# A change to a kernel

A Trainium2 kernel in raw Bass. Each change is traced through the code before it is run; then its result is given, and at the end why.

## The inputs

From the reference program:

~~~python
D_MODEL = 1024
BATCH = 1
SEQ = 128
DEPTH = 1
DEC_BATCH = 1
DEC_SEQ = 256
PAST_LEN = 128
GRID_W = 64
N_HEADS = 8
Q_LORA = 512
KV_LORA = 256
QK_NOPE = 64
QK_ROPE = 32
V_HEAD = 64
QK_HEAD = QK_NOPE + QK_ROPE
ATTN_SCALE = QK_HEAD ** -0.5
ROPE_BASE = 10000.0
Q_BLOCK = 128
FN_GROUPS = 4
FN_GROUP_W = 128
FN_WIDTH = FN_GROUPS * FN_GROUP_W
N_GROUPS = 4
EXPERTS_PER_GROUP = 4
N_EXPERTS = N_GROUPS * EXPERTS_PER_GROUP
TOP_K_EXPERTS = 2
D_EXPERT = 512
EPS = 1e-6
IN_WIDTH = Q_LORA + KV_LORA + QK_ROPE + FN_WIDTH + 2 * D_MODEL
IN_OFFSETS = (Q_LORA, Q_LORA + KV_LORA, Q_LORA + KV_LORA + QK_ROPE, Q_LORA + KV_LORA + QK_ROPE + FN_WIDTH, Q_LORA + KV_LORA + QK_ROPE + FN_WIDTH + D_MODEL)
kernel_name = "hybrid_mla_fnet_hmoe_diffusion_step"
~~~

The reference program's inputs, by name, type and shape:

~~~text
x_prompt: float32 [1, 128, 1024]
x_sample: float32 [1, 256, 1024]
cache_ckv: float32 [1, 1, 128, 256]
cache_kpe: float32 [1, 1, 128, 32]
c: float32 [1, 1024]
c_ctx: float32 [1024]
w_mod: float32 [1, 1024, 6144]
b_mod: float32 [1, 6144]
norm1_g: float32 [1, 1024]
w_in: float32 [1, 1024, 3360]
q_a_norm_g: float32 [1, 512]
w_q_b: float32 [1, 512, 768]
kv_a_norm_g: float32 [1, 256]
w_kv_b: float32 [1, 256, 1024]
q_norm_g: float32 [1, 96]
k_norm_g: float32 [1, 96]
w_attn_o: float32 [1, 512, 1024]
w_fnet: float32 [1, 512, 1024]
w_out: float32 [1, 1024, 1024]
norm2_g: float32 [1, 1024]
w_router_group: float32 [1, 1024, 4]
b_router_group: float32 [1, 4]
w_router_expert: float32 [1, 1024, 16]
b_router_expert: float32 [1, 16]
w_exp_gate: float32 [1, 16, 1024, 512]
w_exp_up: float32 [1, 16, 1024, 512]
w_exp_down: float32 [1, 16, 512, 1024]
~~~

## The kernel

This version passes the check below. Parts that the changes do not touch are left out, as marked.

~~~python
from contextlib import ExitStack
import numpy as np
import concourse.bass as bass
from concourse import mybir
F32 = mybir.dt.float32
I32 = mybir.dt.int32
ALU = mybir.AluOpType
ACT = mybir.ActivationFunctionType
AX = mybir.AxisListType
P = 128
D = 1024
KC = D // P
NT = 3
NTOK = NT * P
Q_LORA, KV_LORA, ROPE, NOPE, VH, H = 512, 256, 32, 64, 64, 8
QKH = NOPE + ROPE
FNW, FG = 512, 4
TOKW = Q_LORA + KV_LORA + ROPE + FNW
GATE0 = TOKW
GRID_W = 64
NG, EPG = 4, 4
NE = NG * EPG
DE = 512
EPS = 1e-6
SCALE = QKH ** -0.5
SLOTS = 64
MAX_TILES = NTOK // SLOTS
ALL_TILES = NE + 2 * NTOK // SLOTS
SLOT_ROWS = -(-(ALL_TILES + 1) * SLOTS // P) * P
CUT = 704
PIECE = 4096
TOKK = 5
RING1 = 4
ESLOTS = 3
C_ID, C_ONE, C_TRI, C_FS, C_SL, C_SC = 0, 128, 256, 384, 512, 1536
C_RC, C_RS, C_DESC, C_STEP, C_EARLIER = 1792, 1824, 1856, 1872, 1878
NCON = 2134
def constants():
# ... lines 39 to 61 left out
    t[:, C_DESC:C_DESC + 16] = np.tile(np.arange(4, 0, -1), 4)[None, :]
    return t.astype(np.float32)
class Steps:
    def __init__(self, sem, names):
        self.sem, self.names, self.count = sem, names, 0
        self.value = {n: i + 1 for i, n in enumerate(names)}
        assert len(self.value) == len(names)
    def at(self, name):
        return self.sem, self.value[name]
    def mark(self, name):
        assert self.names[self.count] == name, (name, self.names[self.count])
        self.count += 1
        return self.sem, 1
PARTS = {"g": 2, "mod": 4}
FILL = [("g", 13), ("g", 14), ("g", 15), ("mod", 1, 0), ("mod", 1, 1), ("g", 12), ("g", 8), ("mod", 1, 2), ("g", 9), ("mod", 1, 3),
        ("g", 10), ("g", 11), ("g", 4), ("mod", 2, 0), ("g", 5), ("mod", 2, 1), ("g", 6), ("g", 7),
        ("g", 0), ("mod", 2, 2), ("g", 1), ("mod", 2, 3), ("g", 2), ("g", 3)]
FILL = [x for f in FILL for x in ([(f[0], f[1], 0), (f[0], f[1], 1)] if len(f) == 2 else [f])]
EARLY_BANK = {13: 5, 14: 6, 15: 0}
EARLY = 6
UNITS = [(h, t) for h in range(H) for t in range(NT)]
AT = [[FILL[n] for n in range(EARLY, len(FILL)) if (n - EARLY) * len(UNITS) // (len(FILL) - EARLY) == u] for u in range(len(UNITS))]
def ends(u):
    return [(k, c) for k, c, part in AT[u] if part == PARTS[k] - 1]
MIDDLE = [("tok", 0), ("T", "c"), ("tok", 1), ("T", 0), ("tok", 2), ("G", 13), ("KV", "c"), ("T", 1), ("G", 14), ("FA", 0), ("FA", 1),
          ("KV", 0), ("XK", "c"), ("QB", 0), ("T", 2), ("FA", 2), ("XK", 0), ("KV", 1), ("FA", 3), ("XQ", 0),
          ("QB", 1), ("XK", 1), ("KV", 2), ("FB", 0), ("XQ", 1), ("QB", 2), ("XK", 2), ("FB", 1), ("G", 15), ("XQ", 2)]
ROW = {"c": 3, 0: 0, 1: 1, 2: 2}
KSLOT = {"c": 0, 1: 1, 2: 2, 0: 3}
DVE_MIDDLE = [("tok", 0), ("T", "c"), ("tok", 1), ("T", 0), ("tok", 2), ("kh", "c"), ("T", 1), ("kn", "c"),
              ("kh", 0), ("kn", 0), ("T", 2), ("qn", 0), ("kh", 1), ("kn", 1), ("qn", 1), ("kh", 2), ("kn", 2), ("qn", 2)]
ACT_MIDDLE = [("tok", 0), ("tok", 1), ("tok", 2), ("vv", "c"), ("rk", "c"), ("ge", 13), ("ge", 14), ("fA", 0), ("fA", 1), ("vv", 0), ("rk", 0),
# ... lines 94 to 111 left out
def dve_order():
# ... lines 113 to 126 left out
    for t in range(NT):
        s += [f"{w} {t} {half}" for w in ("x1", "h2") for half in range(2)]
    return s + ["masks", "slots", "tab"]
def act_order():
    s = ["exp c", "rsx", *(f"hT {t}" for t in range(NT))]
# ... lines 132 to 141 left out
    for t in range(NT):
        s += [f"rs2 {t}"]
        if t:
            s.append(f"h2T {t - 1}")
    return s + ["h2T 2", "weights"]
def program(nc, a):
    ctx = ExitStack()
    with ctx:
        def sb(name, shape, dt=F32):
            return ctx.enter_context(nc.sbuf_tensor(name, shape, dt))
        def sem(name):
            return ctx.enter_context(nc.semaphore(name))
# ... lines 154 to 159 left out
        small = sb("small", [P, 726])
        tab = sb("tab", [1, 67], I32)
        sidx = sb("sidx", [P, 6], I32)
        ident, ones = con[:, C_ID:C_ID + P], con[:, C_ONE:C_ONE + P]
        tri, steps6 = con[:, C_TRI:C_TRI + P], con[:, C_STEP:C_STEP + 6]
        earlier = con[:, C_EARLIER:C_EARLIER + NE * NE].rearrange("p (n k) -> p n k", n=NE)
        dft_c, dft_s = con[:, C_SC:C_SC + P], con[:, C_FS:C_FS + P]
        def piece(n):
            return big[:, n * PIECE:(n + 1) * PIECE]
        wqb = x_sb[:, :, :].rearrange("p a b -> p (a b)").rearrange("p (k n) -> p k n", k=4)
        vv = work[:, 0:2048].rearrange("p (s n) -> p s n", s=4)
# ... lines 171 to 207 left out
        ybuf = big[:, 3 * PIECE:3 * PIECE + 6144].rearrange("p (t c n) -> p t c n", t=NT, c=2)
        xg = work[:, 0:3072].rearrange("p (s j n) -> p s j n", s=ESLOTS, j=2)
        xeT = work[:, 3072:3584].rearrange("p (i g s) -> p i g s", i=4, g=2)
        eg = work[:, 3584:3840]
# ... lines 212 to 215 left out
        def take(n):
            v = small[:, off[0]:off[0] + n]
            off[0] += n
            return v
        kvg, qng, kng, rb = take(256), take(96), take(96), take(20)
        g1T, qgT, shT, a1T = take(8), take(4), take(16), take(16)
# ... lines 222 to 232 left out
        def rtake(n, pat=None, **kw):
            v = work[:, ro[0]:ro[0] + n]
            ro[0] += n
            return v.rearrange(pat, **kw) if pat else v
        lg = rtake(60, "p (t n) -> p t n", t=NT)
        rm, rsum, gp, rm1, rm2, rd, rr = (rtake(3) for _ in range(7))
# ... lines 239 to 241 left out
        MM = MMf[:, 0:48].rearrange("p (t n) -> p t n", t=NT)
        slot = rtake(48, "p (t n) -> p t n", t=NT)
        M12 = rtake(96, "p (c t n) -> p c t n", c=2, t=NT)
        over = rtake(NE * 6, "p (e k) -> p e k", e=NE)
        before = rtake(NE * NE, "p (e k) -> p e k", e=NE)
        nt3, cum = rtake(48, "p (v n) -> p v n", v=3), rtake(51, "p (v n) -> p v n", v=3)
        B = [ctx.enter_context(nc.psum_tensor(f"bank{i}", [P, 512], F32)) for i in range(8)]
        modd = nc.dram_tensor("mod_rows", (2, 4096), F32, kind="Internal").ap()
        slots = nc.dram_tensor("slots", (SLOT_ROWS, D), F32, kind="Internal").ap()
        pe_done, v_done, a_done = sem("pe_done"), sem("dve_done"), sem("act_done")
        PE = Steps(pe_done, pe_steps())
        V = Steps(v_done, dve_order())
        A = Steps(a_done, act_order())
# ... lines 255 to 261 left out
        d_dn = [sem(f"d_dn{s}") for s in range(ESLOTS)]
        d_scat, d_xmore, d_ymore = map(sem, ("d_scatter", "d_xg_more", "d_y_more"))
        d_xg = [sem(f"d_xg{s}") for s in range(ESLOTS)]
        d_y0 = [sem(f"d_y_slot{s}") for s in range(ESLOTS)]
        d_gath = [sem(f"d_gather{t}") for t in range(NT)]
        all_stored = sem("all_stored")
        t_g, t_u, t_xeTp, t_xeTs = map(sem, ("t_gate", "t_up", "t_xeT_psum", "t_xeT_sbuf"))
        t_exp, t_act, t_aTp, t_aTs, t_y, t_ye = map(sem, ("t_exp", "t_act", "t_actT_psum", "t_actT_sbuf", "t_down", "t_y_sbuf"))
        fin, fin_pool, weighted, summed, gated = map(sem, ("y_ready", "y_ready_pool", "y_weighted", "y_summed", "y_gated"))
# ... lines 271 to 273 left out
        ring, n = {}, 0
        order = [("mod0", q) for q in range(4)] + [("tokw", 1), ("gate", 0), ("mod1", 0), ("mod1", 1), ("gate", 1), ("mod1", 2),
                                                   ("mod1", 3), ("gate", 2), ("mod2", 0), ("mod2", 1), ("gate", 3), ("mod2", 2),
                                                   ("mod2", 3), ("attn_o", 0), ("out", 0), ("out", 1)]
        for n, key in enumerate(order):
            ring[key] = (n % RING1, n // RING1 + 1)
        def arrived(eng, key):
            s, k = ring[key]
            eng.wait_ge(d_ring[s], 16 * k)
        def rpiece(key, width):
            s = ring[key][0]
            return big[:, s * PIECE:s * PIECE + (PIECE // width) * width].rearrange("p (k n) -> p k n", n=width)
        used = {("mod0", q): "mod0" for q in range(4)}
        used[("tokw", 1)] = "tok 2"
        GCH = {0: [12, 13, 14, 15], 1: [8, 9, 10, 11], 2: [4, 5, 6, 7], 3: [0, 1, 2, 3]}
        used |= {("gate", q): "fill g %d" % [f[1] for f in FILL if f[0] == "g" and f[1] in GCH[q]][-1] for q in range(4)}
        fills_done, last = {}, None
        for k, c, part in reversed(FILL[EARLY:]):
            if part == PARTS[k] - 1:
                last = "fill %s %d" % (k, c)
            if k == "mod":
                used[(f"mod{c}", part)] = last
        def routed(eng, e):
            return (eng.value_load(tab[0:1, bass.ds(16 + e, 1)], min_val=0, max_val=ALL_TILES),
                    eng.value_load(tab[0:1, bass.ds(e, 1)], min_val=1, max_val=MAX_TILES))
        block = ctx.enter_context(nc.Block())
        @block.sync
        def _(sp):
# ... lines 302 to 304 left out
            sp.dma_start(vrow[24:28, :], a["q_a_norm_g"].rearrange("b (k n) -> (b k) n", n=P)).then_inc(d_vec, 16)
            sp.dma_start(con[:, 0:128], a["const_table"][:, 0:128]).then_inc(d_con, 16)
            sp.dma_start(x_sb[:, 0, :], a["x_prompt"][0]).then_inc(d_x[0], 16)
            for q in range(4):
# ... lines 309 to 317 left out
            sp.dma_start(rb[:, 0:4], a["b_router_group"].to_broadcast([P, NG])).then_inc(d_small, 16)
            sp.dma_start(rb[:, 4:20], a["b_router_expert"].to_broadcast([P, NE])).then_inc(d_small, 16)
            sp.dma_start(ckv[:, 3, :], a["cache_ckv"][0, 0]).then_inc(d_cache, 16)
            sp.dma_start(kpe[:, 3, :], a["cache_kpe"][0, 0]).then_inc(d_cache, 16)
# ... lines 322 to 344 left out
            wd = a["w_exp_down"][0].rearrange("e (k p) n -> p e k n", p=P)
            def load_gate(e, s):
                sp.dma_start(piece(3 * s).rearrange("p (k n) -> p k n", n=DE), wg[:, e]).then_inc(d_gu[s], 16)
            def load_up(e, s):
                sp.dma_start(piece(3 * s + 1).rearrange("p (k n) -> p k n", n=DE), wu[:, e]).then_inc(d_gu[s], 16)
            def load_down(e, s):
                sp.dma_start(piece(3 * s + 2).rearrange("p (k n) -> p k n", n=D), wd[:, e]).then_inc(d_dn[s], 16)
# ... lines 352 to 354 left out
            load(("gate", 0))
            sp.dma_start(con[:, 128:NCON], a["const_table"][:, 128:NCON]).then_inc(d_con2, 16)
            sp.wait_ge(*PE.at("xT2"))
            sp.dma_start(wqb, a["w_q_b"][0].rearrange("(k p) n -> p k n", p=P)).then_inc(d_qb, 16)
# ... lines 359 to 373 left out
            for key in order[14:17]:
                load(key)
            sp.wait_ge(*V.at("modrow 2"))
            for r in range(2):
                sp.dma_start(modd[r, 2048:4096].rearrange("(g n) -> g n", g=4), modrow[r:r + 97:32, :]).then_inc(d_mod2, 16)
            sp.wait_ge(*PE.at("fill mod 2"))
            load(order[17])
            load_gate(0, 0)
            for key in order[18:20]:
                load(key)
            sp.wait_ge(*PE.at("AF 7"))
            sp.dma_start(x_sb[:, 0, :], a["x_prompt"][0]).then_inc(d_xre, 16)
            sp.dma_start(x_sb[:, 1:3, :], a["x_sample"][0].rearrange("(t p) n -> p t n", p=P)).then_inc(d_xre, 16)
            sp.wait_ge(*V.at("u 7"))
            sp.wait_ge(d_mod1, 32)
            sp.wait_ge(d_mod2, 32)
            for v in range(3):
                for r in range(2):
                    sp.dma_start(bc[:, v, r, :], modd[r:r + 1, v * D:(v + 1) * D].to_broadcast([P, D])).then_inc(d_bc, 16)
            sp.dma_start(g2b, a["norm2_g"].to_broadcast([P, D])).then_inc(d_bc, 16)
            sp.dma_start(wr[:, :, 0:NG], a["w_router_group"][0].rearrange("(k p) n -> p k n", p=P)).then_inc(d_bc, 16)
            sp.dma_start(wr[:, :, NG:NG + NE], a["w_router_expert"][0].rearrange("(k p) n -> p k n", p=P)).then_inc(d_bc, 16)
            load_up(0, 0)
            load_up(1, 1)
            sp.wait_ge(*PE.at("out 2 1"))
            load_down(0, 0)
            load_gate(1, 1)
            sp.wait_ge(*V.at("h2 2 1"))
            load_down(1, 1)
            load_gate(2, 2)
            def load_rows(e, s):
                first = sp.value_load(tab[0:1, bass.ds(16 + e, 1)], min_val=0, max_val=ALL_TILES - 1)
                row = sp.snap(first * SLOTS)
                for g in range(2):
                    sp.dma_start(xg[SLOTS * g:SLOTS * (g + 1), s], slots[bass.ds(row, 2 * SLOTS), g * 512:(g + 1) * 512].rearrange(
                        "(j p) n -> p j n", j=2)).then_inc(d_xg[s], 16)
            sp.wait_ge(d_scat, 6 * 16)
            sp.wait_ge(*V.at("tab"))
            for s in range(ESLOTS):
                load_rows(s, s)
            sp.wait_ge(*PE.at("router 2"))
            load_up(2, 2)
            load_down(2, 2)
            def store(T2, tile, buf, done):
                row = sp.snap(tile * SLOTS)
                sp.wait_ge(t_ye, T2)
                for g in range(2):
                    sp.dma_start(slots[bass.ds(row, SLOTS), g * 512:(g + 1) * 512], ye[SLOTS * g:SLOTS * (g + 1), buf, :]).then_inc(done, 16)
            def results(e, s):
                first, tiles = routed(sp, e)
                def at(j):
                    t = nc.s_assert_within(sp.snap(first + j), 0, ALL_TILES - 1, skip_runtime_bounds_check_because=
                                           "16 experts' counts, 768 in all, are at most 28 tiles")
                    return sp.snap(t + 2), t
                store(*at(0), s, d_y0[s])
                with sp.If(tiles > 1):
                    store(*at(1), ESLOTS, d_ymore)
                    with sp.If(tiles > 2):
                        with sp.Fori(2, tiles) as j:
                            T2, t = at(j)
                            row = sp.snap(t * SLOTS)
                            for g in range(2):
                                sp.dma_start(xg[SLOTS * g:SLOTS * (g + 1), s, 1, :], slots[bass.ds(row, SLOTS), g * 512:(g + 1) * 512]).then_inc(d_xmore, 16)
                            store(T2, t, ESLOTS, d_ymore)
            def expert(e, s):
                results(e, s)
                load_gate(e + ESLOTS, s)
                load_up(e + ESLOTS, s)
                load_rows(e + ESLOTS, s)
                load_down(e + ESLOTS, s)
            with sp.Fori(0, (NE - ESLOTS) // ESLOTS) as g:
                for s in range(ESLOTS):
                    expert(g * ESLOTS + s, s)
            expert(NE - ESLOTS - 1, (NE - ESLOTS - 1) % ESLOTS)
            results(NE - 3, (NE - 3) % ESLOTS)
            for r in range(2):
                sp.dma_start(g5[:, r, :], modd[r:r + 1, 3 * D:4 * D].to_broadcast([P, D])).then_inc(d_g5, 16)
            results(NE - 2, (NE - 2) % ESLOTS)
            results(NE - 1, (NE - 1) % ESLOTS)
            for t in range(NT):
                sp.wait_ge(fin, t + 1)
                sp.wait_ge(fin_pool, t + 1)
                dst = a["y_prompt"][0] if t == 0 else a["y_sample"][0, (t - 1) * P:t * P, :]
                sp.dma_start(dst, x_sb[:, t, :]).then_inc(d_out, 16)
            sp.wait_ge(d_out, 16 * NT)
            sp.wait_ge(d_outc, 32)
        @block.gpsimd
        def _(pool):
            nc.gpsimd.memset(c32, 0.0).then_inc(zero_done, 1)
            nc.gpsimd.memset(bmod, 0.0).then_inc(zero_done, 1)
            nc.gpsimd.memset(epsc, EPS).then_inc(zero_done, 1)
            nc.gpsimd.memset(yTt[:, 0:D], 0.0).then_inc(zero_done, 1)
            pool.wait_ge(*V.at("slots"))
            for s in range(ESLOTS):
                pool.wait_ge(d_y0[s], 16)
            pool.wait_ge(d_ymore, 16)
            for t in range(NT):
                for c in range(2):
                    nc.gpsimd.indirect_dma_start(slots, bass.IndirectOffsetOnAxis(ap=sidx[:, 2 * t + c:2 * t + c + 1], axis=0),
                                                 h2[:, t, :], None).then_inc(d_scat, 16)
            pool.wait_ge(all_stored, 1)
            for t in range(NT):
                for c in range(2):
                    nc.gpsimd.indirect_dma_start(ybuf[:, t, c, :], None, slots,
                                                 bass.IndirectOffsetOnAxis(ap=sidx[:, 2 * t + c:2 * t + c + 1], axis=0)).then_inc(d_gath[t], 16)
            pool.wait_ge(d_g5, 32)
            for t in range(NT):
                y0 = ybuf[:, t, 0, CUT:D]
                pool.wait_ge(summed, t + 1)
# ... lines 483 to 486 left out
        def _(pe):
# ... lines 488 to 498 left out
            def modulation(j, bank, quarters=range(4)):
                for q in quarters:
                    arrived(pe, (f"mod{j}", q))
                    for k in (2 * q, 2 * q + 1):
                        for g in range(4):
                            i = mm(bank[32 * g:32 * g + 32, :], (c32_late if j else c32)[:, k, :],
                                   rpiece((f"mod{j}", q), 2048)[:, k % 2, 512 * g:512 * g + 512], start=(k == 0), stop=(k == KC - 1))
                return i
            pe.wait_ge(*V.at("vec out"))
            modulation(0, B[7]).then_inc(*PE.mark("mod0"))
# ... lines 509 to 576 left out
            def heads_T(src, step):
                for h in range(H):
                    i = tr(B[5 + h // 4][0:QKH, (h % 4) * P:(h % 4 + 1) * P], src[:, h, :], ident)
                i.then_inc(*PE.mark(step))
            last_x = []
            def xk(r):
                pe.wait_ge(*V.at(f"kn {r}"))
                pe.wait_ge(*A.at(last_x[-1] if last_x else "fA 1"))
                heads_T(kh, f"XK {r}")
                last_x.append(f"kT {r}")
            def xq(t):
                pe.wait_ge(*V.at(f"qn {t}"))
                pe.wait_ge(*A.at(last_x[-1]))
                heads_T(qh, f"XQ {t}")
                last_x.append(f"qT {t}")
# ... lines 592 to 606 left out
            def fourier_ch(part):
                if part == 0:
                    pe.wait_ge(*A.at("fA 3"))
                    for pair in range(2):
                        b = (B[7], B[0])[pair]
                        mm(b[:, :], dft_c, fA[:, 2 * pair:2 * pair + 2, 0:256], start=True, stop=False)
                        i = mm(b[:, :], dft_s, fA[:, 2 * pair:2 * pair + 2, 256:512], start=False, stop=True)
                else:
                    pe.wait_ge(*A.at("yT 0"))
                    mm(B[7][:, :], dft_c, fA[:, :, 512:640], start=True, stop=False)
                    i = mm(B[7][:, :], dft_s, fA[:, :, 640:768], start=False, stop=True)
                i.then_inc(*PE.mark(f"FB {part}"))
            def scores(u):
                h, t = UNITS[u]
                if u >= 2:
                    pe.wait_ge(*A.at(f"p {u - 2}"))
                else:
                    pe.wait_ge(*A.at("qT 2"))
                k0, kn = (384, P) if t == 0 else (0, 384)
                mm(B[1 + u % 2][:, 0:kn], qT[0:QKH, h, t * P:(t + 1) * P], kT[0:QKH, h, k0:k0 + kn], start=True,
                   stop=True).then_inc(*PE.mark(f"S {u}"))
# ... lines 628 to 654 left out
            def probs_T(u):
                h, t = UNITS[u]
                pe.wait_ge(*V.at(f"pn {u}"))
                if u >= 2:
                    pe.wait_ge(*A.at(f"pT {u - 2}"))
                for kt in range(1 if t == 0 else 3):
                    i = tr(B[3 + u % 2][:, kt * P:(kt + 1) * P], probs[:, u % 2, kt * P:(kt + 1) * P], ident)
                i.then_inc(*PE.mark(f"PT {u}"))
            def pv(u):
                h, t = UNITS[u]
                pair = h // 2
                pe.wait_ge(*A.at(f"pT {u}"))
                if u % 6 == 0 and pair >= 2:
                    pe.wait_ge(*V.at(f"oT {pair - 2}"))
                slots = [3] if t == 0 else [0, 1, 2]
                o = B[5 + pair % 2][VH * (h % 2):VH * (h % 2) + VH, t * P:(t + 1) * P]
                for n, s in enumerate(slots):
                    i = mm(o, vv[:, s, h * VH:(h + 1) * VH], pT[:, u % 2, n * P:(n + 1) * P], start=(n == 0), stop=(n == len(slots) - 1))
                i.then_inc(*PE.mark(f"PV {u}"))
            def early_gate(c):
                for part in range(2):
                    fill("g", c, part)
# ... lines 677 to 702 left out
            OB = [(5, 6), (7, 0), (5, 6)]
# ... lines 704 to 732 left out
            i.then_inc(*PE.mark("rank"))
            pe.wait_ge(*V.at("tab"))
            def rows_T(s, j, rows_in):
                pe.wait_ge(*rows_in)
                for q in range(4):
                    i = tr(B[2][:, q * P:(q + 1) * P], xg[:, s, j, q * P:(q + 1) * P], ident)
                i.then_inc(t_xeTp, 1)
            def tile(T1, s, weights_in, between):
                wgu = big[:, 3 * s * PIECE:(3 * s + 2) * PIECE].rearrange("p (w k n) -> p w k n", w=2, k=KC)
                wdn = piece(3 * s + 2).rearrange("p (k n) -> p k n", n=D)
                pe.wait_ge(t_xeTs, T1)
                pe.wait_ge(d_gu[s], weights_in[0])
                for w in range(2):
                    for k in range(KC):
                        for g in range(2):
                            i = mm(B[4 * w][SLOTS * g:SLOTS * (g + 1), 0:256], xeT[:, k % 4, k // 4, :], wgu[:, w, k, g * 256:(g + 1) * 256],
                                   start=(k == 0), stop=(k == KC - 1))
                    i.then_inc(t_u if w else t_g, 1)
                between()
                pe.wait_ge(t_act, T1)
                for q in range(2):
                    i = tr(B[3][:, q * P:(q + 1) * P], actv[:, q * P:(q + 1) * P], ident)
                i.then_inc(t_aTp, 1)
                pe.wait_ge(t_aTs, T1)
                pe.wait_ge(d_dn[s], weights_in[1])
                pe.wait_ge(t_ye, T1)
                for f in range(4):
                    for g in range(2):
                        i = mm(B[1][SLOTS * g:SLOTS * (g + 1), :], actT[:, f % 2, f // 2, :], wdn[:, f, g * 512:(g + 1) * 512],
                               start=(f == 0), stop=(f == 3))
                i.then_inc(t_y, 1)
            def expert(e, s, n, last=False):
                first, tiles = routed(pe, e)
                more = pe.value_load(tab[0:1, bass.ds(33 + e, 1)], min_val=0, max_val=ALL_TILES)
                times = (lambda c, k: pe.snap(c * k)) if not isinstance(n, int) else (lambda c, k: c * k)
                n_gu, n_dn = times(n, 32), times(n, 16)
                s_next = (s + 1) % ESLOTS
                n_next = n_gu if s_next else times(n + 1, 32)
                def next_expert():
                    if not last:
                        rows_T(s_next, 0, (d_xg[s_next], n_next))
                def after_first():
                    with pe.If(tiles > 1):
                        rows_T(s, 1, (d_xg[s], n_gu))
                    if not last:
                        with pe.If(tiles < 2):
                            next_expert()
                def after_second():
                    if not last:
                        with pe.If(tiles < 3):
                            next_expert()
                tile(pe.snap(first + 1), s, (n_gu, n_dn), after_first)
                with pe.If(tiles > 1):
                    tile(pe.snap(first + 2), s, (n_gu, n_dn), after_second)
                    with pe.If(tiles > 2):
                        with pe.Fori(2, tiles) as j:
                            rows_T(s, 1, (d_xmore, pe.snap((more + j) * 32 - 32)))
                            tile(pe.snap(first + j + 1), s, (n_gu, n_dn), lambda: None)
                        next_expert()
            rows_T(0, 0, (d_xg[0], 32))
            with pe.Fori(0, NE // ESLOTS) as g:
                for s in range(ESLOTS):
                    expert(g * ESLOTS + s, s, g + 1)
            expert(NE - 1, (NE - 1) % ESLOTS, NE // ESLOTS + 1, last=True)
        @block.vector
        def _(v):
            ts, tt, cp, stt = nc.vector.tensor_scalar, nc.vector.tensor_tensor, nc.vector.tensor_copy, nc.vector.scalar_tensor_tensor
            def order(eng=v):
                eng.drain()
            def rsqrt(r, m, w):
                tt(w, r, r, ALU.mult)
                order()
                tt(w, w, m, ALU.mult)
                order()
                ts(w, w, -0.5, 1.5, ALU.mult, ALU.add)
                order()
                return tt(r, r, w, ALU.mult)
            v.wait_ge(*A.at("exp c"))
            ts(erow[0:16, :], erow[0:16, :], 1.0, None, ALU.add)
            order()
            nc.vector.reciprocal(erow[0:16, :], erow[0:16, :])
            order()
            tt(srow[0:16, :], vrow[0:16, :], erow[0:16, :], ALU.mult).then_inc(*V.mark("silu c"))
            v.wait_ge(*PE.at("vecT"))
            cp(g1T, B[0][:, 16:24])
            cp(qgT, B[0][:, 24:28])
            v.wait_ge(zero_done, 3)
            cp(c32[:, :, 0:2], B[0][:, 32:48].rearrange("p (r k) -> p k r", r=2)).then_inc(*V.mark("vec out"))
            v.wait_ge(*A.at("rsx"))
            ts(msx, ssx, EPS, None, ALU.add)
# ... lines 823 to 845 left out
            def tok(t):
                b = 1 if t % 2 == 0 else 4
                v.wait_ge(*A.at(f"rs {t}"))
                if t == 0:
                    v.wait_ge(d_small, 80)
                ts(ms[:, 8:10], ss[:, 8:10], EPS, None, ALU.add)
                order()
                rsqrt(rs[:, 8:10], ms[:, 8:10], nw[:, 8:10]).then_inc(*V.mark(f"nr {t}"))
                order()
                v.wait_ge(*A.at(f"kpe {t}"))
                stt(out=ckv[:, t, :], in0=B[b + 1][:, 0:256], scalar=rs[:, 9:10], in1=kvg, op0=ALU.mult,
                    op1=ALU.mult).then_inc(*V.mark(f"ckv {t}"))
            def lora(r):
                v.wait_ge(*PE.at(f"T {r}"))
                if r != "c":
                    for k in range(4):
                        ts(qaT[:, k, r * P:(r + 1) * P], B[7][:, k * P:(k + 1) * P], qgT[:, k:k + 1], None, ALU.mult)
                cp(ckvT[:, :, ROW[r], :], B[0][:, 0:256].rearrange("p (k n) -> p k n", k=2)).then_inc(*V.mark(f"Tev {r}"))
            def k_in(r):
                v.wait_ge(*A.at(f"vv {r}"))
                if r != "c":
                    v.wait_ge(*PE.at("XK %s" % {0: "c", 1: 0, 2: 1}[r]))
                for half in range(2):
                    cp(kh[:, 4 * half:4 * half + 4, 0:NOPE], B[3 + half][:, :].rearrange("p (h n) -> p h n", h=4)[:, :, 0:NOPE])
                if r == "c":
                    v.wait_ge(d_cache, 32)
                else:
                    v.wait_ge(*A.at(f"kpe {r}"))
                cp(kh[:, :, NOPE:QKH], kpe[:, ROW[r], :].unsqueeze(1).to_broadcast([P, H, ROPE])).then_inc(*V.mark(f"kh {r}"))
# ... lines 875 to 905 left out
            def kn(r):
                head_norm(kh, kng, r, f"rk {r}", f"kn {r}")
            def qn(t):
                v.wait_ge(*A.at(f"qh {t}"))
                head_norm(qh, qng, t, f"rq {t}", f"qn {t}")
# ... lines 911 to 913 left out
            def row_max(u):
                h, t = UNITS[u]
                v.wait_ge(*PE.at(f"S {u}"))
                nc.vector.tensor_reduce(mx[:, u % 2:u % 2 + 1], B[1 + u % 2][:, 0:P if t == 0 else 384], AX.X, ALU.max)
                order()
                ts(mx[:, 2 + u % 2:3 + u % 2], mx[:, u % 2:u % 2 + 1], -SCALE, None, ALU.mult).then_inc(*V.mark(f"mx {u}"))
            def normalise(u):
                h, t = UNITS[u]
                v.wait_ge(*A.at(f"p {u}"))
                nc.vector.reciprocal(ri[:, u % 2:u % 2 + 1], sm[:, u % 2:u % 2 + 1])
                order()
                pr = probs[:, u % 2, 0:P if t == 0 else 384]
                ts(pr, pr, ri[:, u % 2:u % 2 + 1], None, ALU.mult).then_inc(*V.mark(f"pn {u}"))
            def filled(kind, c):
                if kind == "mod":
                    v.wait_ge(*PE.at(f"fill mod {c}"))
                    if c == 2:
                        v.wait_ge(d_mod1, 32)
                    tt(modrow, B[7][:, :], bmod[:, c, :], ALU.add).then_inc(*V.mark(f"modrow {c}"))
                else:
                    v.wait_ge(*A.at(f"ge {c}"))
                    ts(gates[:, c, :], gates[:, c, :], 1.0, None, ALU.add)
                    order()
                    nc.vector.reciprocal(gates[:, c, :], gates[:, c, :])
            def pair_out(pair):
                v.wait_ge(*PE.at(f"PV {6 * pair + 5}"))
                cp(oT[:, pair, :], B[5 + pair % 2][:, 0:NTOK]).then_inc(*V.mark(f"oT {pair}"))
# ... lines 941 to 986 left out
            def b4(x):
                return x.unsqueeze(2).to_broadcast([P, NT, 4])
            desc = con[:, C_DESC:C_DESC + 4].unsqueeze(1).to_broadcast([P, NT, 4])
            def first_max(out, x, m):
                nc.vector.tensor_reduce(m, x, AX.X, ALU.max)
                order()
                tt(t4, x, b4(m), ALU.is_ge)
                order()
                tt(t4, t4, desc, ALU.mult)
                order()
                nc.vector.tensor_reduce(rr, t4, AX.X, ALU.max)
                order()
                tt(out, t4, b4(rr), ALU.is_equal)
                order()
# ... lines 1001 to 1021 left out
            v.wait_ge(*PE.at("rank"))
            tt(over, B[0][:, 48:64].unsqueeze(2).to_broadcast([P, NE, 6]), steps6.unsqueeze(1).to_broadcast([P, NE, 6]), ALU.is_gt)
            order()
            nc.vector.tensor_reduce(nt3[:, 0, :], over, AX.X, ALU.add)
            order()
            tt(before, nt3[:, 0, :].unsqueeze(1).to_broadcast([P, NE, NE]), earlier, ALU.mult)
            order()
            nc.vector.tensor_reduce(cum[:, 0, 0:16], before, AX.X, ALU.add)
            order()
            stt(out=slot, in0=cum[:, 0, 0:16].unsqueeze(1).to_broadcast([P, NT, 16]), scalar=float(SLOTS),
                in1=B[0][:, 0:48].rearrange("p (t n) -> p t n", t=NT), op0=ALU.mult, op1=ALU.add)
            order()
# ... lines 1034 to 1036 left out
            order()
            cp(sidx[:, :], fsl.rearrange("p t c -> p (t c)")).then_inc(*V.mark("slots"))
            ts(nt3[:, 1, :], nt3[:, 0, :], -2.0, 0.0, ALU.add, ALU.max)
            ts(nt3[:, 2, :], nt3[:, 0, :], -1.0, None, ALU.add)
            order()
            for w in (1, 2):
                tt(before, nt3[:, w, :].unsqueeze(1).to_broadcast([P, NE, NE]), earlier, ALU.mult)
                order()
                nc.vector.tensor_reduce(cum[:, w, 0:16], before, AX.X, ALU.add)
                order()
            tt(cum[:, :, 16:17], cum[:, :, 15:16], nt3[:, :, 15:16], ALU.add)
            order()
            cp(tab[0:1, 0:16], nt3[0:1, 0, :])
            cp(tab[0:1, 16:67], cum[0:1].rearrange("p v n -> p (v n)")).then_inc(*V.mark("tab"))
            v.wait_ge(*A.at("weights"))
            nc.vector.tensor_reduce(rsum, e2, AX.X, ALU.add)
# ... lines 1053 to 1060 left out
            v.drain().then_inc(t_ye, 1)
            def tile(T1, buf, stored):
                v.wait_ge(t_exp, T1)
                ts(eg, eg, 1.0, None, ALU.add)
                order()
                nc.vector.reciprocal(eg, eg)
                order()
                tt(eg, eg, B[0][:, 0:256], ALU.mult)
                order()
                v.wait_ge(t_u, T1)
                tt(actv, eg, B[4][:, 0:256], ALU.mult).then_inc(t_act, 1)
                v.wait_ge(*stored)
                v.wait_ge(t_y, T1)
                cp(ye[:, buf, :], B[1][:, :]).then_inc(t_ye, 1)
            def expert(e, s, n):
                first, tiles = routed(v, e)
                extra = v.value_load(tab[0:1, bass.ds(50 + e, 1)], min_val=0, max_val=ALL_TILES)
                tile(v.snap(first + 1), s, (d_y0[s], v.snap(n * 32 - 16) if not isinstance(n, int) else n * 32 - 16))
                with v.If(tiles > 1):
                    tile(v.snap(first + 2), ESLOTS, (d_ymore, v.snap(extra * 32 + 16)))
                    with v.If(tiles > 2):
                        with v.Fori(2, tiles) as j:
                            tile(v.snap(first + j + 1), ESLOTS, (d_ymore, v.snap((extra + j) * 32 - 16)))
            with v.Fori(0, NE // ESLOTS) as g:
                for s in range(ESLOTS):
                    expert(g * ESLOTS + s, s, g + 1)
            expert(NE - 1, (NE - 1) % ESLOTS, NE // ESLOTS + 1)
            for s in range(ESLOTS):
                v.wait_ge(d_y0[s], 16 + 32 * len(range(s, NE, ESLOTS)))
            extra = v.value_load(tab[0:1, 66:67], min_val=0, max_val=ALL_TILES)
            stored = v.snap(extra * 32 + 16)
            v.wait_ge(d_ymore, stored)
            cp(nwx, msx).then_inc(all_stored, 1)
            v.wait_ge(d_g5, 32)
# ... lines 1095 to 1103 left out
        def _(act):
            av = nc.scalar.activation
            def rsqrt0(out, mean, bias=0.0):
                av(out, mean, ACT.Ln, bias=bias)
                act.drain()
                return av(out, out, ACT.Exp, scale=-0.5)
# ... lines 1110 to 1129 left out
            for q, done in enumerate(d_y0 + [d_ymore]):
                act.dma_start(slots[cuts[q] * P:cuts[q + 1] * P, :].rearrange("(c p) n -> p c n", p=P),
                              yTt[:, 0:D].unsqueeze(1).to_broadcast([P, cuts[q + 1] - cuts[q], D])).then_inc(done, 16)
            def tok(t):
                b = 1 if t % 2 == 0 else 4
# ... lines 1135 to 1147 left out
            def values(r):
                act.wait_ge(*PE.at(f"KV {r}"))
                for half in range(2):
                    i = av(vv[:, KSLOT[r], half * 256:(half + 1) * 256].rearrange("p (h n) -> p h n", h=4),
                           B[3 + half][:, :].rearrange("p (h n) -> p h n", h=4)[:, :, NOPE:128], ACT.Copy)
                i.then_inc(*A.mark(f"vv {r}"))
            def rstart(name):
                act.wait_ge(*V.at(name))
                rsqrt0(rs[:, 0:8], ms[:, 0:8]).then_inc(*A.mark(name))
            def q_in(t):
                act.wait_ge(*PE.at(f"QB {t}"))
                if t:
                    act.wait_ge(*PE.at(f"XQ {t - 1}"))
                for half in range(2):
                    i = av(qh[:, 4 * half:4 * half + 4, :], B[1 + half][:, 0:384].rearrange("p (h n) -> p h n", h=4), ACT.Copy)
                i.then_inc(*A.mark(f"qh {t}"))
            def heads_out(dst, lo, pstep, step):
                act.wait_ge(*PE.at(pstep))
                for half in range(2):
                    i = av(dst[0:QKH, 4 * half:4 * half + 4, lo:lo + P], B[5 + half][0:QKH, :].rearrange("p (h n) -> p h n", h=4), ACT.Copy)
                i.then_inc(*A.mark(step))
            def fourier_seq(g):
                bl, bx = (B[5], B[6]) if g < 2 else (B[7], B[0])
                act.wait_ge(*PE.at(f"FA {g}"))
                av(fA[:, g, 0:512], bl[:, :], ACT.Copy)
                av(fA[:, g, 512:768], bx[:, 0:256], ACT.Copy).then_inc(*A.mark(f"fA {g}"))
            def fourier_ch(part):
                act.wait_ge(*PE.at(f"FB {part}"))
                if part == 0:
                    for done in d_y0 + [d_ymore]:
                        act.wait_ge(done, 16)
                    for pair in range(2):
                        i = av(yT[:, 2 * pair:2 * pair + 2, P:NTOK], (B[7], B[0])[pair][:, :].rearrange("p (g n) -> p g n", g=2), ACT.Copy)
                else:
                    i = av(yT[:, :, 0:P], B[7][:, :].rearrange("p (g n) -> p g n", g=4), ACT.Copy)
                i.then_inc(*A.mark(f"yT {part}"))
            def gate_exp(c):
                act.wait_ge(*PE.at(f"fill g {c}"))
                av(gates[:, c, :], B[EARLY_BANK.get(c, 0)][:, 0:NTOK], ACT.Exp,
                   scale=-1.0).then_inc(*A.mark(f"ge {c}"))
# ... lines 1188 to 1192 left out
            def exps(u):
                h, t = UNITS[u]
                act.wait_ge(*V.at(f"mx {u}"))
                if u >= 2:
                    act.wait_ge(*PE.at(f"PT {u - 2}"))
                n = P if t == 0 else 384
                av(probs[:, u % 2, 0:n], B[1 + u % 2][:, 0:n], ACT.Exp, scale=SCALE, bias=mx[:, 2 + u % 2:3 + u % 2],
                   accum_out=sm[:, u % 2:u % 2 + 1])
                act.drain().then_inc(*A.mark(f"p {u}"))
# ... lines 1202 to 1213 left out
            def h2T_out(t):
                act.wait_ge(*PE.at(f"h2T {t}"))
                b = 1 if t % 2 == 0 else 3
                for half in range(2):
                    i = av(h2T[:, 4 * half:4 * half + 4, t * P:(t + 1) * P], B[b + half][:, :].rearrange("p (k n) -> p k n", k=4), ACT.Copy)
                i.then_inc(*A.mark(f"h2T {t}"))
# ... lines 1220 to 1230 left out
            h2T_out(2)
            act.wait_ge(*V.at("tab"))
            av(e2, e2, ACT.Exp)
            av(rd, rd, ACT.Exp).then_inc(*A.mark("weights"))
            act.wait_ge(*V.at("tab"))
            def rows_T(T1):
                act.wait_ge(t_xeTp, T1)
                av(xeT, B[2][:, :].rearrange("p (i g s) -> p i g s", i=4, g=2), ACT.Copy).then_inc(t_xeTs, 1)
            def tile(T1, between):
                act.wait_ge(t_g, T1)
                av(eg, B[0][:, 0:256], ACT.Exp, scale=-1.0).then_inc(t_exp, 1)
                between()
                act.wait_ge(t_aTp, T1)
                av(actT, B[3][:, 0:256].rearrange("p (j g s) -> p j g s", j=2, g=2), ACT.Copy).then_inc(t_aTs, 1)
            def expert(e, s, n, last=False):
                first, tiles = routed(act, e)
                def after_first():
                    if last:
                        with act.If(tiles > 1):
                            rows_T(act.snap(first + 2))
                    else:
                        rows_T(act.snap(first + 2))
                def after_second():
                    if not last:
                        with act.If(tiles < 3):
                            rows_T(act.snap(first + 3))
                tile(act.snap(first + 1), after_first)
                with act.If(tiles > 1):
                    tile(act.snap(first + 2), after_second)
                    with act.If(tiles > 2):
                        with act.Fori(2, tiles) as j:
                            rows_T(act.snap(first + j + 1))
                            tile(act.snap(first + j + 1), lambda: None)
                        if not last:
                            rows_T(act.snap(first + tiles + 1))
# ... lines 1266 to 1273 left out
INS = ["x_prompt", "x_sample", "cache_ckv", "cache_kpe", "c", "c_ctx", "w_mod", "b_mod", "norm1_g", "w_in", "q_a_norm_g", "w_q_b",
       "kv_a_norm_g", "w_kv_b", "q_norm_g", "k_norm_g", "w_attn_o", "w_fnet", "w_out", "norm2_g", "w_router_group",
       "b_router_group", "w_router_expert", "b_router_expert", "w_exp_gate", "w_exp_up", "w_exp_down"]
OUTS = [("y_prompt", (1, P, D)), ("y_sample", (1, 2 * P, D)), ("new_ckv", (1, 1, P, KV_LORA)), ("new_kpe", (1, 1, P, ROPE))]
def kernel(**inputs):
# ... lines 1279 to 1282 left out
    for name in INS:
        x = np.ascontiguousarray(inputs[name])
        arrays[f"in_{name}"] = x
        aps[name] = nc.dram_tensor(f"in_{name}", x.shape, mybir.dt.from_np(x.dtype), kind="ExternalInput").ap()
    arrays["in_const_table"] = constants()
    aps["const_table"] = nc.dram_tensor("in_const_table", (P, NCON), F32, kind="ExternalInput").ap()
    for name, shape in OUTS:
        aps[name] = nc.dram_tensor(f"out_{name}", shape, F32, kind="ExternalOutput").ap()
# ... lines 1291 to 1294 left out
~~~

## The check

Each version is built for the chip and then run in the instruction-level simulator with its race detector on. The run must end, and the outputs must be finite and agree with the reference within bounds. A version can fail by a data race, a semaphore race, a deadlock, NaN or inf, wrong values, a read of memory that it has not written, or a refusal by the build. The simulator fills memory that was never written with NaN and refuses most reads of bytes that still belong to an earlier tile. The race detector takes semaphore waits and drains, with what follows from them, as order. Queue order serves between TensorE's matmuls and transposes, except in the row-tile case below; on another engine it does not order a compute instruction's write after an earlier compute instruction's read, whatever the distance. It also counts as data races, when nothing orders them, two engines on one PSUM bank and 32-partition quadrant, reads included; two matmuls from different row tiles of one tiling mode into one bank and quadrant; and two Pool instructions in which different Q7 cores both read or both write the same 16 partitions, the cores being counted from each operand's start partition. A wait on an engine's compute instruction covers its earlier compute instructions. Most reads of SBUF or PSUM bytes last written under another tensor's name are refused, padding included.

## Change 1, to the kernel above

~~~diff
--- before.py
+++ after.py
@@ -401,55 +401,65 @@
             sp.wait_ge(*V.at("h2 2 1"))
             load_down(1, 1)
             load_gate(2, 2)
-            def load_rows(e, s):
-                first = sp.value_load(tab[0:1, bass.ds(16 + e, 1)], min_val=0, max_val=ALL_TILES - 1)
-                row = sp.snap(first * SLOTS)
+            def rows(t):
+                t = nc.s_assert_within(t, 0, ALL_TILES - 1, skip_runtime_bounds_check_because=
+                                       "16 experts' counts, 768 in all, are at most 28 tiles")
+                return sp.snap(t * SLOTS)
+            def load_tile(row, s, j, done):
                 for g in range(2):
-                    sp.dma_start(xg[SLOTS * g:SLOTS * (g + 1), s], slots[bass.ds(row, 2 * SLOTS), g * 512:(g + 1) * 512].rearrange(
-                        "(j p) n -> p j n", j=2)).then_inc(d_xg[s], 16)
+                    sp.dma_start(xg[SLOTS * g:SLOTS * (g + 1), s, j, :], slots[bass.ds(row, SLOTS), g * 512:(g + 1) * 512]).then_inc(done, 16)
+            def load_rows(row, first, tiles, s):
+                load_tile(row, s, 0, d_xg[s])
+                with sp.If(tiles > 1):
+                    load_tile(rows(first + 1), s, 1, d_xg[s])
+                with sp.If(tiles < 2):
+                    for g in range(2):
+                        sp.dma_start(xg[g:g + 1, s, 1, :], slots[0:1, 0:512]).then_inc(d_xg[s], 16)
             sp.wait_ge(d_scat, 6 * 16)
             sp.wait_ge(*V.at("tab"))
             for s in range(ESLOTS):
-                load_rows(s, s)
+                first, tiles = routed(sp, s)
+                load_rows(rows(first), first, tiles, s)
             sp.wait_ge(*PE.at("router 2"))
             load_up(2, 2)
             load_down(2, 2)
-            def store(T2, tile, buf, done):
-                row = sp.snap(tile * SLOTS)
+            def store(T2, row, buf, done):
                 sp.wait_ge(t_ye, T2)
                 for g in range(2):
                     sp.dma_start(slots[bass.ds(row, SLOTS), g * 512:(g + 1) * 512], ye[SLOTS * g:SLOTS * (g + 1), buf, :]).then_inc(done, 16)
-            def results(e, s):
-                first, tiles = routed(sp, e)
-                def at(j):
-                    t = nc.s_assert_within(sp.snap(first + j), 0, ALL_TILES - 1, skip_runtime_bounds_check_because=
-                                           "16 experts' counts, 768 in all, are at most 28 tiles")
-                    return sp.snap(t + 2), t
-                store(*at(0), s, d_y0[s])
+            def results(e, s, first, tiles):
+                store(sp.snap(first + 2), rows(first), s, d_y0[s])
                 with sp.If(tiles > 1):
-                    store(*at(1), ESLOTS, d_ymore)
+                    store(sp.snap(first + 3), rows(first + 1), ESLOTS, d_ymore)
                     with sp.If(tiles > 2):
                         with sp.Fori(2, tiles) as j:
-                            T2, t = at(j)
-                            row = sp.snap(t * SLOTS)
-                            for g in range(2):
-                                sp.dma_start(xg[SLOTS * g:SLOTS * (g + 1), s, 1, :], slots[bass.ds(row, SLOTS), g * 512:(g + 1) * 512]).then_inc(d_xmore, 16)
-                            store(T2, t, ESLOTS, d_ymore)
+                            row = rows(first + j)
+                            load_tile(row, s, 1, d_xmore)
+                            store(sp.snap(first + j + 2), row, ESLOTS, d_ymore)
             def expert(e, s):
-                results(e, s)
-                load_gate(e + ESLOTS, s)
-                load_up(e + ESLOTS, s)
-                load_rows(e + ESLOTS, s)
+                first, tiles = routed(sp, e)
+                next_first, next_tiles = routed(sp, e + ESLOTS)
+                next_row, last = rows(next_first), sp.snap(first + tiles)
+                def refill():
+                    load_rows(next_row, next_first, next_tiles, s)
+                    load_gate(e + ESLOTS, s)
+                    load_up(e + ESLOTS, s)
+                with sp.If(tiles < 3):
+                    sp.wait_ge(t_u, last)
+                    refill()
+                results(e, s, first, tiles)
+                with sp.If(tiles > 2):
+                    refill()
                 load_down(e + ESLOTS, s)
             with sp.Fori(0, (NE - ESLOTS) // ESLOTS) as g:
                 for s in range(ESLOTS):
                     expert(g * ESLOTS + s, s)
             expert(NE - ESLOTS - 1, (NE - ESLOTS - 1) % ESLOTS)
-            results(NE - 3, (NE - 3) % ESLOTS)
+            results(NE - 3, (NE - 3) % ESLOTS, *routed(sp, NE - 3))
             for r in range(2):
                 sp.dma_start(g5[:, r, :], modd[r:r + 1, 3 * D:4 * D].to_broadcast([P, D])).then_inc(d_g5, 16)
-            results(NE - 2, (NE - 2) % ESLOTS)
-            results(NE - 1, (NE - 1) % ESLOTS)
+            results(NE - 2, (NE - 2) % ESLOTS, *routed(sp, NE - 2))
+            results(NE - 1, (NE - 1) % ESLOTS, *routed(sp, NE - 1))
             for t in range(NT):
                 sp.wait_ge(fin, t + 1)
                 sp.wait_ge(fin_pool, t + 1)
@@ -765,15 +775,15 @@
                 first, tiles = routed(pe, e)
                 more = pe.value_load(tab[0:1, bass.ds(33 + e, 1)], min_val=0, max_val=ALL_TILES)
                 times = (lambda c, k: pe.snap(c * k)) if not isinstance(n, int) else (lambda c, k: c * k)
-                n_gu, n_dn = times(n, 32), times(n, 16)
+                n_gu, n_dn, n_xg = times(n, 32), times(n, 16), times(n, 64)
                 s_next = (s + 1) % ESLOTS
-                n_next = n_gu if s_next else times(n + 1, 32)
+                n_next = n_xg if s_next else times(n + 1, 64)
                 def next_expert():
                     if not last:
                         rows_T(s_next, 0, (d_xg[s_next], n_next))
                 def after_first():
                     with pe.If(tiles > 1):
-                        rows_T(s, 1, (d_xg[s], n_gu))
+                        rows_T(s, 1, (d_xg[s], n_xg))
                     if not last:
                         with pe.If(tiles < 2):
                             next_expert()
@@ -789,7 +799,7 @@
                             rows_T(s, 1, (d_xmore, pe.snap((more + j) * 32 - 32)))
                             tile(pe.snap(first + j + 1), s, (n_gu, n_dn), lambda: None)
                         next_expert()
-            rows_T(0, 0, (d_xg[0], 32))
+            rows_T(0, 0, (d_xg[0], 64))
             with pe.Fori(0, NE // ESLOTS) as g:
                 for s in range(ESLOTS):
                     expert(g * ESLOTS + s, s, g + 1)
~~~

### Trace

1. The diff, in order.
 - `load_rows` now calls `load_tile` for xg[:, s, 0], then for xg[:, s, 1] if `tiles > 1`. Otherwise two fillers copy `slots[0:1, 0:512]` to xg partitions 0 and 1, j=1. All of these increment d_xg[s].
 - `store` takes a row; `results` takes first and tiles.
 - SP's `expert` loads both table entries. With `tiles < 3` it waits t_u, then refills xg, gate and up before `results`. Otherwise the refill comes after `results`, and down always comes last.
 - PE waits d_xg at 64n instead of 32n.

2. d_xg counts. Tile 0 gives 2 x 16. Tile 1 gives 2 x 16, or the two fillers give 2 x 16. Each round is therefore 64 in either case.
 - Expert 0 waits 64.
 - Expert 1 is reached by `next_expert` with s_next=1 and n=1: 64.
 - Expert 3 comes from s=2, s_next=0, n=1: `times(n + 1, 64)` = 128.
 - Expert 15 comes from expert 14 (g=4, n=5): 384 = 6 x 64, and slot 0 serves experts 0, 3, 6, 9, 12 and 15.
 
 The counts agree.

3. Can rounds mix on d_xg[s] or d_gu[s]? With `tiles < 3` the refill for e+3 follows `sp.wait_ge(t_u, last)`, where last = first + tiles; otherwise it comes after `results`. PE increments t_u to that value only after expert e's final up matmul. That follows its waits d_xg[s] >= 64n and d_gu[s] >= 32n. Each next increment is ordered after the old wait, so this closes.

4. Is anything in slot s still read when it is refilled? xg[:, s, 0] and xg[:, s, 1] are read by `rows_T`, whose output passes through t_xeTs before the tile's matmuls. Gate and up are read by the matmuls that t_u covers. With first=0 and tiles=2, last=2 and both tiles have been through gate and up. With tiles > 2, the refill follows `results`, whose last `store` waits t_ye for the last tile. Down is loaded after `results` in both cases, and t_ye follows t_y. SBUF is safe.

5. Does the t_u wait make a cycle? Take expert 0 with tiles=2; SP waits t_u >= 2.
 - Tile 1's down needs t_ye >= 1, given by the initial drain.
 - V's copy waits d_y0[0] >= 16, given by the zero fill.
 - Tile 2's gate and up then run. They need xg[:, 0, 1], loaded at the start.
 - They do not need expert 0's stores.
 
 For expert 3, V needs d_y0[0] >= 48 for its first tile. Those stores were issued in `results(0)`, before SP reaches expert 3. d_ymore for an earlier expert's extras is likewise issued earlier. PE's look-ahead rows for e+1 were issued in the refill of e-2. No cycle appears.

6. Do the real row loads overlap stores in DRAM? Expert e+3's 64-row tiles start at its own `first`, a prefix count, and expert e's stores go to e's own tiles. They are disjoint, so loading ahead of the store is sound for these. The Pool scatter is covered by `sp.wait_ge(d_scat, 6 * 16)`.

7. Does the filler's DRAM source also keep clear of the stores? It reads `slots[0:1, 0:512]`, a fixed row. Expert 0's `first` is the sum over earlier experts, 0. Its `store` with g=0 thus writes slots rows 0 to 63, columns 0 to 511. The filler's bytes lie inside that store's bytes.

8. Run e=0 with tiles < 3 and expert 3 having one tile. SP waits t_u >= last and issues the fillers for expert 3, reading row 0 and incrementing d_xg[0]. It then issues gate and up and enters `results(0)`. The store waits only `sp.wait_ge(t_ye, T2)` with T2=2, then writes rows 0 to 63. t_ye comes from V after expert 0's down matmuls. Those wait for d_xg[0] at 64, or for slot 1, never for d_xg[0] at 128. The filler read and the store are both in flight with no wait between them.

9. Run e=1 with expert 4 having one tile. `results(0)` has issued its store, which increments d_y0[0] to 48. SP never waits d_y0. V waits d_y0[0] >= 48 only in expert 3's first tile. SP's wait at e=1 is t_u for expert 1, which precedes that. So the filler for expert 4 reads row 0 while the store of it may be in flight. With one-tile experts the refills at e=2 and e=3 stand the same, because t_u for expert 3 does not need V's copy of expert 3. The initial filler for expert 2 is also open against expert 0's store, since PE waits d_xg[2] only during expert 1.

10. Could the shared SP queue order them? The Trainium skill's DMA page says that two DMAs through the same engine are not ordered. A later read can see stale data, nothing orders DMAs across the 16 engines, and the author's ordering is the completion semaphore. The one-row filler and the 64-row store also have different slowest dims, so they can use different engines. Queue position does not close it.

11. Does the branch occur? There are 768 assignments over 16 experts, a mean of 48 against SLOTS=64, so one-tile experts are the usual case. The fault is avoided if experts 2 to 6 are all above 64 assignments. If every expert had two tiles the sum would be 32, above ALL_TILES = 28. The exact routing is not printed, but a one-tile expert among these is very likely.

12. Would values suffer? xg[:, s, 1] of a one-tile expert is not transposed, so filler bytes are never used. Either version of row 0 is finite and was written by the scatter, the zero fill or the store. Wrong values, NaN and unwritten reads do not follow.

13. Remaining places. `rows` asserts the same bounds as before. The filler operands are legal DRAM-to-SBUF copies of equal shape. Growth in SP registers cannot be totalled from the printed lines, and nothing there shows a refusal.

14. Forecast. The counts, SBUF reuse and progress hold. The fillers' fixed source row 0 overlaps expert 0's result store in DRAM with no semaphore between them, in both orders. The race detector should report a data race there first.

Verdict before the run: it fails with a data race (chance of passing: 6 in 100).

### Result

The version failed with a data race.

~~~text
RaceCondition: Single-core race (core 0)
READ(slots) without proper synchronization with prior op WRITE(slots) that updates d_y_slot0 to 32, but this READ only waited on d_y_slot0 >= 16. Both are SDMA packets (numbered per (queue, engine) ring, over the whole run, in the order their producers registered them): prior is packets on HWDGE queue of SP (qSPDynamicHW) engines 0,1,2,3,4,5,6,7,8,9,10,11,12,13,14,15 (#88 on engine 0); current is packets on HWDGE queue of SP (qSPDynamicHW) engines 0 (#93 on engine 0): same ring (engine 0), but no packet from #88 up to (not including) #93 carries DMB, and a bit on the later packet itself orders [cut]
Prior Instruction I-440 :  SP DMACopy out=[dt.float32@slots_set:R[SP_tmp_438][[1024, 64], [1, 512]], R64[SP_bcreg1_lo:SP_bcreg1_hi]] in=[dt.float32@hT_set:[[3072, 64], [1, 512]], R64[SP_bcreg1_lo:SP_bcreg1_hi]] queue=qSPDynamicHW mode=Copy oob_is_err=True cce_op=AluOpType.bypass single_packet=False ant_dge_precooked=False  update:S[d_y_slot0]+=16
Current Instruction I-645 :  SP DMACopy out=[dt.float32@work_set+1536:[[5632, 1], [1, 512]]] in=[dt.float32@slots_set:[[512, 1], [1, 512]]] queue=qSPDynamicHW mode=Copy oob_is_err=True cce_op=AluOpType.bypass single_packet=False ant_dge_precooked=True  update:S[d_xg1]+=16
~~~

## Trying a fix

Step 9 found this fault: I-645 is its expert-4 filler (d_xg1, `slots[0:1, 0:512]`), I-440 expert 0's g=0 store, d_y_slot0 at 32 against a waited 16. The message's end is cut. Filler values are unused, so an external input that the kernel never writes suffices as source, without delaying the refill.

~~~diff
--- before.py
+++ after.py
@@ -415,5 +415,5 @@
                 with sp.If(tiles < 2):
                     for g in range(2):
-                        sp.dma_start(xg[g:g + 1, s, 1, :], slots[0:1, 0:512]).then_inc(d_xg[s], 16)
+                        sp.dma_start(xg[g:g + 1, s, 1, :], a["const_table"][0:1, 0:512]).then_inc(d_xg[s], 16)
             sp.wait_ge(d_scat, 6 * 16)
             sp.wait_ge(*V.at("tab"))
~~~

Both fillers now read row 0 of `const_table`, an external input with 2134 float32 columns that no printed line writes. The overlap with any store to `slots` is gone. Sizes, destinations and the 64 per round on d_xg[s] stay. Real row loads read tiles disjoint from earlier experts' stores, and t_u or t_ye guards slot reuse. The remaining risk is a second fault in the early refill that the first race hid; none appears in the printed lines. Chance of passing: 90 in 100.

The patched version passed the check.

The pass confirms that changing the fillers' source cures the fault: no wait or ordering edge was added, each round on `d_xg[s]` still totals 64, and the early refill stays before `results` when `tiles < 3`. Nothing of the change is given up. The forecast's worry about a second fault was not borne out under the routing that ran. The patched version was not run on a chip. The printed lines show no other place to mend.

## Why change 1 failed

The Trainium skill's DMA page decides the case: a shared ring does not make an earlier write land before a later read, and the completion semaphore does. Before the change no dummy copy existed. Each load read from its own expert's `first` onward, which never reaches back to expert 0's first tile once that expert's store is issued.

On a chip the order would be equally open. The values would not suffer: for a one-tile expert `rows_T(s, 1, ...)` is skipped, so the filler bytes are never used. That reading comes from the code and is not run.

The trace in hindsight. Steps 7, 9 and 10 decided it, and they hold for a filler issued after the store. The count in step 9 holds too: 16 + 32 = 48 after both halves, and expert 3's wait is 2 x 32 - 16 = 48. Step 10's refusal of queue order is borne out, since both packets sit on engine 0's ring and are still unordered. Step 11 argued from unprinted routing; the executed filler settles that a one-tile expert occurs in a slot 1 refill. Step 8's expert 3 filler and step 9's initial expert 2 filler were not the reported pair. In both, the filler is issued before expert 0's store, and within one ring a later packet's write comes after an earlier packet's read. Step 9's "also open" for expert 2 and step 14's "in both orders" missed this: where the store's row 0 goes out on engine 0, the filler's ring, that order is closed without a semaphore. The patched version changes only the source from step 7, and its pass fits steps 2 to 6 on counts, reuse, progress and the real row loads.

To carry over. When a dummy DMA is added only to keep a semaphore count level, check its fixed source against every later or in-flight write to that buffer, even if the copied bytes are never used.
